# A change to a kernel

A Trainium2 kernel in Tile. Each change is traced through the code before it is run; then its result is given, and at the end why.

## The inputs

From the reference program:

~~~python
D_MODEL = 1024
BATCH = 1
SEQ = 512
DEPTH = 2
N_MIXERS = 2
PLE_DIM = 256
ATT_HEADS = 16
ATT_HEAD_DIM = 64
ATT_WIDTH = ATT_HEADS * ATT_HEAD_DIM
QUERY_BLOCK = 128
REC_HEADS = 8
REC_KEY_DIM = 128
REC_VAL_DIM = 128
REC_WIDTH = REC_HEADS * REC_KEY_DIM
REC_VWIDTH = REC_HEADS * REC_VAL_DIM
CHUNK = 64
N_ATT_LAYERS = (DEPTH + 1) // 2
N_REC_LAYERS = DEPTH // 2
EPS = 1e-6
kernel_name = "fox_hgrn2_interleaved_hybrid"
_drawn_inputs = setup_inputs
def setup_inputs(seed: int = 0) -> dict:
    key = jax.random.key(seed)
    ks = jax.random.split(key, 14)
    nrm = jax.random.normal
    D = D_MODEL
    return {
        "x": nrm(ks[0], (BATCH, SEQ, D), jnp.float32),
        "p": nrm(ks[1], (DEPTH, BATCH, SEQ, PLE_DIM), jnp.float32),
        "norm_pre": 1.0 + 0.05 * nrm(ks[2], (DEPTH, D), jnp.float32),
        "norm_post": 1.0 + 0.05 * nrm(ks[3], (DEPTH, D), jnp.float32),
        "att_w_in": nrm(ks[4], (N_ATT_LAYERS, D, 4 * ATT_WIDTH + ATT_HEADS), jnp.float32) * D ** -0.5,
        "att_b_f": jax.random.uniform(ks[5], (N_ATT_LAYERS, ATT_HEADS), jnp.float32, 1.0, 6.0),
        "att_w_out": nrm(ks[6], (N_ATT_LAYERS, ATT_WIDTH, D), jnp.float32) * ATT_WIDTH ** -0.5,
        "rec_w_in": nrm(ks[7], (N_REC_LAYERS, D, 2 * REC_WIDTH + 2 * REC_VWIDTH), jnp.float32) * D ** -0.5,
        "rec_lb": 1.0 + 0.1 * nrm(ks[8], (DEPTH, REC_WIDTH), jnp.float32),
        "rec_out_norm": 1.0 + 0.05 * nrm(ks[9], (N_REC_LAYERS, REC_VAL_DIM), jnp.float32),
        "rec_w_out": nrm(ks[10], (N_REC_LAYERS, REC_VWIDTH, D), jnp.float32) * REC_VWIDTH ** -0.5,
        "ple_w_proj": nrm(ks[11], (DEPTH, PLE_DIM, D), jnp.float32) * PLE_DIM ** -0.5,
        "ple_w_gate": nrm(ks[12], (DEPTH, D, D), jnp.float32) * D ** -0.5,
    }
def setup_inputs(seed=0):
    import zlib
    import numpy as np
    out = dict(_drawn_inputs(seed))
    spreads = {}
    factors = {}
    for name, (base, spread) in spreads.items():
        noise = np.random.default_rng([zlib.crc32(name.encode()), seed]).standard_normal(out[name].shape)
        drawn = base * np.exp(spread * noise) if base else spread * noise
        out[name] = __import__('jax').numpy.asarray(drawn.astype(out[name].dtype))
    for name, factor in factors.items():
        out[name] = (out[name] * factor).astype(out[name].dtype)
    return out
~~~

## The kernel

This version passes the check below. Parts that the changes do not touch are left out, as marked.

~~~python
from contextlib import ExitStack, nullcontext
from functools import partial
from itertools import islice
import concourse.bass as bass
import concourse.tile as tile
from concourse import mybir
from concourse.masks import make_identity, make_causal_mask
from concourse._compat import with_exitstack
F32 = mybir.dt.float32
F32R = mybir.dt.float32r
BF16 = mybir.dt.bfloat16
U8 = mybir.dt.uint8
AF = mybir.ActivationFunctionType
ALU = mybir.AluOpType
AX = mybir.AxisListType.X
PE, DVE = mybir.EngineType.PE, mybir.EngineType.DVE
PSUM = bass.MemoryType.PSUM
P = 128
S = 512
D = 1024
KT = D // P
NT = S // P
EPS = 1e-6
NEG = -1e30
LB_MIN = 0.34
NWAKE = 9
LEAD = 6
REC = [(4, 4, 8)] * 6 + [(4, 4, 5), (3, 3, 9)]
FILL_END = (2, 2, 2, 0, 2, 0, 2, 0, 2, 3, 1, 1, 0, 0)
EARLY, LATE = (0, 1, 2), (3, 4, 5, 6, 7)
C_NPRE = (0, 8)
C_NPOST = (16, 24)
C_LB0, C_LB1 = 32, 40
C_OG = 48
C_BF = 49
NVEC = 50
@with_exitstack
def tile_fox_hgrn2(
    ctx: ExitStack,
    tc: tile.TileContext,
    xT: bass.AP,
    pT: bass.AP,
    vec: bass.AP,
    wfl: bass.AP,
    wA0: bass.AP,
    wB0: bass.AP,
    wA1: bass.AP,
    wB1: bass.AP,
    wo: bass.AP,
    wgC: bass.AP,
    wgA: bass.AP,
    wpl: bass.AP,
    out: bass.AP,
):
    nc = tc.nc
    ve, ac, gp, pe = nc.vector, nc.scalar, nc.gpsimd, nc.tensor
    const = ctx.enter_context(tc.tile_pool(name="const", bufs=1))
    big = ctx.enter_context(tc.tile_pool(name="big", bufs=1))
    wp = ctx.enter_context(tc.tile_pool(name="wp", bufs=3))
    tmp = ctx.enter_context(tc.tile_pool(name="tmp", bufs=2))
    small = ctx.enter_context(tc.tile_pool(name="small", bufs=4))
    ps = ctx.enter_context(tc.tile_pool(name="ps", bufs=4, space=PSUM))
    def psA():
        return ps.tile([P, S], F32, name="psA", tag="A", bufs=2)
    def psB():
        return ps.tile([P, S], F32, name="psB", tag="B", bufs=6)
    vecs = const.tile([P, NVEC], F32, name="vecs")
    nc.sync.dma_start(vecs, vec)
    idle = const.tile([P, S], BF16, name="idle")
    ve.memset(idle, 0.0)
    seed = const.tile([P, 1], F32, name="seed")
# ... lines 72 to 74 left out
    for _ in range(NWAKE):
        pe.matmul(out=wake, lhsT=idle[:, 0:P], rhs=idle, start=True, stop=True)
    ident = const.tile([P, P], F32, name="ident")
    make_identity(nc, ident)
    cmask = const.tile([P, S], BF16, name="cmask")
    gp.memset(cmask, 0.0)
    make_causal_mask(nc, cmask[:, S - P:S], -NEG)
    ones1 = const.tile([P, 1], F32, name="ones1")
    gp.memset(ones1, 1.0)
    mhalf = const.tile([P, NT], F32, name="mhalf")
    gp.memset(mhalf, -0.5)
    def col(c):
        return vecs[:, c:c + 1]
    def first(on=True):
        return tc.high_priority() if on else nullcontext()
    def fetch(ap):
        raw = wp.tile([P, D], F32, name="w_raw", tag="w_raw")
        nc.sync.dma_start(raw, ap)
        return raw
    def load_w(ap, dst=None, raw=None, eng=ve):
        if raw is None:
            raw = fetch(ap)
        if dst is None:
            dst = (wp.tile([P, D], F32R, name="w_hi", tag="w_hi", bufs=2),
                   wp.tile([P, D], F32R, name="w_lo", tag="w_lo", bufs=2))
        hi, lo = dst
        if isinstance(hi, list):
            for i in range(2):
                split(hi[i], lo[i], raw[:, i * S:(i + 1) * S], eng)
        else:
            split(hi, lo, raw, eng)
        return hi, lo
    def kcols(w, k):
        if isinstance(w, list):
            return w[k // 4][:, k % 4 * P:(k % 4 + 1) * P]
        return w[:, k * P:(k + 1) * P]
    def three(out_ps, sta, mov, start, stop):
        pe.matmul(out=out_ps, lhsT=sta[0], rhs=mov[0], start=start, stop=False)
        pe.matmul(out=out_ps, lhsT=sta[1], rhs=mov[0], start=False, stop=False)
        pe.matmul(out=out_ps, lhsT=sta[0], rhs=mov[1], start=False, stop=stop)
    def steps(o, w, src, done):
        for k in range(KT):
            three(o, (kcols(w[0], k), kcols(w[1], k)), (src[0][k], src[1][k]), k == 0, k == KT - 1)
            if k == KT - 1:
                done(o)
            yield
    def lin_a(w, src, alloc=psA):
        o = alloc()
        for _ in steps(o, w, src, lambda o: None):
            pass
        return o
    class Fill:
        def __init__(self):
            self.gens = []
        def add(self, *gens):
            self.gens.extend(gens)
        def run(self, n=1000):
            while n and self.gens:
                try:
                    next(self.gens[0])
                    n -= 1
                except StopIteration:
                    self.gens.pop(0)
    def lin_c(ws, src):
        banks = [psA(), psA(), psB(), psB()]
        for k in range(KT):
            (hi, lo), j = ws[k // 2], k % 2
            cs = [slice(j * S + o * P, j * S + (o + 1) * P) for o in range(4)]
            for b, c in zip(banks, cs):
                pe.matmul(out=b, lhsT=hi[:, c], rhs=src[0][k], start=k == 0, stop=False)
                pe.matmul(out=b, lhsT=lo[:, c], rhs=src[0][k], start=False, stop=False)
            for b, c in zip(banks, cs):
                pe.matmul(out=b, lhsT=hi[:, c], rhs=src[1][k], start=False, stop=k == KT - 1)
        return banks
    def lin_b_tok(chunks, src, half, ready=(), between=None, at=0):
        banks = [psA(), psA(), psB(), psB()] if half % 2 == 0 else [psB() for _ in range(4)]
        for kp in range(4):
            w = ready[kp] if kp < len(ready) else None
            if not isinstance(w, tuple):
                w = load_w(chunks[kp], raw=w)
            for j in range(2):
                k = 2 * kp + j
                f = slice(j * 512, (j + 1) * 512)
                for t in range(NT):
                    c = slice(t * P, (t + 1) * P)
                    three(banks[t], (src[0][k][:, c], src[1][k][:, c]), (w[0][:, f], w[1][:, f]), k == 0, k == KT - 1)
            if between and kp == at:
# ... lines 162 to 164 left out
    def t2(name, dt=F32):
        turn[0] = (turn[0] + 1) % turn[1]
        return tmp.tile([P, S], dt, name=name, tag=f"t2{turn[0]}", bufs=1)
    class Stat:
        def __init__(self):
            self.acc = tmp.tile([P, S], F32, name="ss_acc", tag="ss_acc", bufs=1)
            self.n = 0
            self.rest = self.part = None
        def add(self, src, last=False):
            if self.n == 0:
                ac.activation(out=self.acc, in_=src, func=AF.Square)
            else:
                sq = t2("sq")
                with first(last):
                    ac.activation(out=sq, in_=src, func=AF.Square)
                if last:
                    self.part = sq
                else:
                    ve.tensor_tensor(out=self.acc, in0=self.acc, in1=sq, op=ALU.add)
            self.n += 1
        def mean(self, src, rest):
            ss = psB()
            for t in range(NT):
                pe.matmul(out=ss[:, t:t + 1], lhsT=src[:, t * P:(t + 1) * P], rhs=ones1, start=True, stop=True)
            ms = small.tile([P, NT], F32, name="ms", tag="ms")
            if rest is None:
                ve.tensor_scalar(out=ms, in0=ss[:, 0:NT], scalar1=1.0 / D, scalar2=EPS, op0=ALU.mult, op1=ALU.add)
            else:
                ve.scalar_tensor_tensor(out=ms, in0=ss[:, 0:NT], scalar=1.0 / D, in1=rest, op0=ALU.mult, op1=ALU.add)
            return ms
        def most(self):
            self.rest = self.mean(self.acc, None)
        def rstd(self):
            ms = self.mean(self.part or self.acc, self.rest)
            r = small.tile([P, NT], F32, name="rs", tag="rs")
            gp.tensor_tensor(out=r, in0=ms, in1=mhalf, op=ALU.pow)
            return r
    def spread(r, copy=True):
        rb = psB()
        for t in range(NT):
            pe.matmul(out=rb[:, t * P:(t + 1) * P], lhsT=r[:, t:t + 1].broadcast_to([P, P]), rhs=ident, start=True, stop=True)
        if not copy:
            return rb
        rs = tmp.tile([P, S], F32, name="rbc", tag="rbc", bufs=1)
        ac.copy(rs, rb)
        return rs
    def slots(tag, dt=F32R, ks=range(KT)):
        return [big.tile([P, S], dt, name=f"{tag}{k}", tag=f"{tag}{k}") for k in ks]
    def pair_big(tag):
        return slots(tag + "h"), slots(tag + "l")
    def split(dst_hi, dst_lo, src, eng=ve):
        ins = ac.copy(dst_hi, src)
        eng.tensor_tensor(out=dst_lo, in0=src, in1=dst_hi.bitcast(F32), op=ALU.subtract)
        return ins
    def split_scaled(dst_hi, dst_lo, src, s):
        if isinstance(s, float):
            ins = ac.mul(dst_hi, src, s)
        else:
            ins = ac.activation(out=dst_hi, in_=src, func=AF.Copy, scale=s)
        ve.scalar_tensor_tensor(out=dst_lo, in0=src, scalar=s, in1=dst_hi.bitcast(F32), op0=ALU.mult, op1=ALU.subtract)
        return ins.ins
    def scaled_norm(dst, k, src, gcol, rb):
        un = t2("un")
        ve.scalar_tensor_tensor(out=un, in0=src, scalar=col(gcol + k), in1=rb, op0=ALU.mult, op1=ALU.mult)
        split(dst[0][k], dst[1][k], un)
    class Ahead:
        def __init__(self, layer, y, ple):
            self.st = self.zg = None
            self.layer, self.y, self.ple = layer, y, ple
            self.begun = []
        def load(self, o, dst=None, eng=ve):
            self.begun.append(self.out(o, load_w(wo[self.layer, o], dst, eng=eng)))
        def room(self, mem):
            self.mem = mem
        def load1(self):
            self.load(1, (self.mem[0][0:2], self.mem[1][0:2]), gp if self.layer == 0 else ve)
        def load_emb(self, part):
            raw = fetch((pT[self.layer], wpl[self.layer, 0], wpl[self.layer, 1])[part])
            for k in range(2):
                b = 2 + 2 * part + k
                split(self.mem[0][b], self.mem[1][b], raw[:, k * S:(k + 1) * S], gp if self.layer == 0 else ve)
        def embed(self, o, done):
            hi, lo = self.mem
            b = psB()
            c = slice(o % 4 * P, (o % 4 + 1) * P)
            for k in range(2):
                w = 4 + o // 4 * 2 + k
                three(b, (hi[w][:, c], lo[w][:, c]), (hi[2 + k], lo[2 + k]), k == 0, k == 1)
                if k == 1:
                    done(b)
                yield
        def early(self, o):
            yield from self.embed(o, lambda b: ac.copy(self.ple(o), b))
        def out(self, o, w=None):
            w = w or load_w(wo[self.layer, o])
            yield from steps(psB() if o in (2, 3) else psA(), w, self.y, lambda b: self.evac(o, b))
        def evac(self, o, b):
            self.st.add(b, last=o == KT - 1)
            with first(o == KT - 1):
                ac.activation(out=self.zg[o], in_=b, func=AF.Copy, scale=col(C_NPOST[self.layer] + o))
    def layer_tail(layer, h, ah, zg, last=False):
        st = ah.st = Stat()
        ah.zg, hm = zg, ah.mem
        for g in ah.begun:
            for _ in g:
                pass
        for o in range(len(ah.begun), KT - 1):
            eng = gp if not last and o == len(ah.begun) else ve
            for _ in ah.out(o, load_w(wo[layer, o], eng=eng)):
                pass
        eb = []
        fill = Fill()
        fill.add(*[ah.embed(o, eb.append) for o in LATE])
        with tc.manual_schedule(engines={PE}):
            for _ in ah.out(KT - 1):
                pass
            st.most()
            fill.run(2)
            with first():
                rs = st.rstd()
            fill.run(4)
            with first():
                rb = spread(rs, copy=False)
            fill.run()
        ws = [load_w(wgC[layer, c]) for c in range(2)]
        raws = [fetch(wgC[layer, c]) for c in range(2, 4)]
        def low(k):
            ve.tensor_tensor(out=hm[1][k], in0=h[k], in1=hm[0][k].bitcast(F32), op=ALU.subtract)
        with tc.manual_schedule(engines={DVE}):
            for k in range(KT):
                with first():
                    t = t2("zn")
                    ve.tensor_tensor(out=t, in0=rb, in1=zg[k], op=ALU.mult)
                    ve.tensor_tensor(out=h[k], in0=h[k], in1=t, op=ALU.add)
                    ac.copy(hm[0][k], h[k])
                    if k:
                        low(k - 1)
                if k in (4, 6):
                    ws.append(load_w(None, raw=raws[k // 2 - 2]))
            with first():
                low(KT - 1)
        for o, b in zip(LATE, eb):
            ac.copy(ah.ple(o), b)
        def gated(o, b, f=slice(0, S)):
            sg = t2("sgm")[:, f]
            ac.activation(out=sg, in_=b[:, f], func=AF.Sigmoid)
            ve.tensor_tensor(out=sg, in0=sg, in1=ah.ple(o)[:, f], op=ALU.mult)
            ve.tensor_tensor(out=h[o][:, f], in0=h[o][:, f], in1=sg, op=ALU.add)
            if last:
                nc.sync.dma_start(out[o][:, f], h[o][:, f])
            else:
                nxt(o)
        if not last:
            xg = pair_big("b2")
            stn = Stat()
            def nxt(o):
                split_scaled(xg[0][o], xg[1][o], h[o], col(C_NPRE[1] + o))
                stn.add(h[o])
        banks = lin_c(ws, hm)
        ws = [load_w(wgA[layer, o]) for o in range(2)]
        for o, b in enumerate(banks):
            gated(o, b)
        for o in range(4, KT):
            w = ws.pop(0)
            if last and o == KT - 1:
                for i in range(2):
                    f = slice(i * S // 2, (i + 1) * S // 2)
                    b = psA()
                    for k in range(KT):
                        three(b[:, f], (kcols(w[0], k), kcols(w[1], k)), (hm[0][k][:, f], hm[1][k][:, f]), k == 0, k == KT - 1)
                    gated(o, b, f)
            else:
                b = lin_a(w, hm)
                if o + 2 < KT:
                    ws.append(load_w(wgA[layer, o - 2]))
                gated(o, b)
        return None if last else (xg, stn)
    h = slots("h", F32)
    xg = pair_big("b2")
    st = Stat()
    w_raw = wp.tile([P, D], F32, name="w_raw", tag="w_raw")
    w_first = (wp.tile([P, D], F32R, name="w_hi", tag="w_hi", bufs=2),
               wp.tile([P, D], F32R, name="w_lo", tag="w_lo", bufs=2))
    ready = [w_first]
    made_x = []
    for k in range(KT):
        if k < 2:
            f = slice(k * S, (k + 1) * S)
            nc.sync.dma_start(w_raw[:, f], wB0[0][:, f])
        nc.sync.dma_start(h[k], xT[:, k, :])
        made_x.append(split_scaled(xg[0][k], xg[1][k], h[k], col(C_NPRE[0] + k)))
        if k < 2:
            ve.tensor_copy(w_first[0][:, f], w_raw[:, f])
            ve.tensor_tensor(out=w_first[1][:, f], in0=w_raw[:, f], in1=w_first[0][:, f].bitcast(F32), op=ALU.subtract)
        if k in (3, 5):
            ready.append(fetch(wB0[k // 2]))
    v = [s.rearrange("p (h two d) -> p h two d", two=2, d=64) for s in slots("b3h") + slots("b3l")]
    def evac_v(half, banks):
        for t in range(NT):
            bv = banks[t].rearrange("p (h d) -> p h d", d=64)
            for q in range(2):
                d = v[4 * t + 2 * half + q]
                split_scaled(d[:, :, 0, :], d[:, :, 1, :], bv[:, 4 * q:4 * q + 4, :], r0[:, t:t + 1])
    def squares():
        with tc.issue_after(made_x[3]):
            for k in range(KT):
                st.add(h[k])
    banks = lin_b_tok(wB0[0:4], xg, 0, ready, squares, 2)
    r0 = st.rstd()
    rb = []
    banks1 = lin_b_tok(wB0[4:8], xg, 1, between=lambda: rb.append(spread(r0)))
    evac_v(0, banks)
    u = pair_big("b1")
    for k in range(KT):
        scaled_norm(u, k, h[k], C_NPRE[0], rb[0])
    evac_v(1, banks1)
    att = ctx.enter_context(ExitStack())
    ap_ = att.enter_context(tc.tile_pool(name="att", bufs=2))
    wf = ap_.tile([P, KT, 16], F32, name="wf", tag="wf", bufs=1)
    nc.sync.dma_start(wf, wfl)
    wfs = ap_.tile([P, KT, P], F32R, name="wfs", tag="PTh")
    ve.memset(wfs.bitcast(F32), 0.0)
    split(wfs[:, :, 0:16], wfs[:, :, 32:48], wf)
    fb = psA()
    for k in range(KT):
# ... lines 390 to 395 left out
    ve.tensor_tensor(out=z, in0=fb[0:nh, :], in1=z, op=ALU.add)
    za = t2("fla")[0:nh, :]
    ve.scalar_tensor_tensor(out=za, in0=z, scalar=-1.0, in1=z, op0=ALU.mult, op1=ALU.max)
    expz = ac.activation(out=za, in_=za, func=AF.Exp, scale=-1.0)
    def vrow(c):
        return vecs[:, c:c + 8]
    with tc.issue_after(expz.ins):
        lbt = const.tile([P, 8], F32, name="lbt")
        oml = const.tile([P, 8], F32, name="oml")
        e0 = const.tile([P, 8], F32, name="e0")
        e1 = const.tile([P, 8], F32, name="e1")
        mx = const.tile([P, 8], F32, name="mx")
        ve.tensor_tensor(out=mx, in0=vrow(C_LB0), in1=vrow(C_LB1), op=ALU.max)
        ve.tensor_tensor(out=e0, in0=vrow(C_LB0), in1=mx, op=ALU.subtract)
        ve.tensor_tensor(out=e1, in0=vrow(C_LB1), in1=mx, op=ALU.subtract)
        ac.activation(out=e0, in_=e0, func=AF.Exp)
        ac.activation(out=e1, in_=e1, func=AF.Exp)
        ve.tensor_tensor(out=mx, in0=e0, in1=e1, op=ALU.add)
        ve.reciprocal(out=mx, in_=mx)
        ve.tensor_tensor(out=e0, in0=e0, in1=mx, op=ALU.mult)
        ve.tensor_tensor(out=e1, in0=e1, in1=mx, op=ALU.mult)
        ve.tensor_tensor(out=e1, in0=e0, in1=e1, op=ALU.add)
        ve.tensor_tensor(out=lbt, in0=e1, in1=e0, op=ALU.subtract)
        ve.tensor_scalar(out=oml, in0=lbt, scalar1=-1.0, scalar2=1.0, op0=ALU.mult, op1=ALU.add)
    ac.activation(out=za, in_=za, func=AF.Ln, bias=1.0)
    ve.scalar_tensor_tensor(out=z, in0=z, scalar=0.0, in1=za, op0=ALU.min, op1=ALU.subtract)
# ... lines 422 to 424 left out
    ve.tensor_tensor_scan(out=ccum, data0=onesr, data1=z, initial=0.0, op0=ALU.mult, op1=ALU.add)
    ch = ap_.tile([P, S], F32R, name="ch", tag="qh", bufs=1)[0:nh, :]
    cl = ap_.tile([P, S], F32R, name="cl", tag="ql", bufs=1)[0:nh, :]
    split(ch, cl, ccum)
    cc = ap_.tile([2 * nh, S], F32R, name="cc", bufs=1)
    nc.sync.dma_start(cc[0:2 * nh:2, :].bitcast(F32), ch.bitcast(F32))
# ... lines 431 to 433 left out
    def out_gate(o):
        ac.activation(out=gs[o], in_=lin_a(wg[o] if o < 2 else load_w(wA0[16 + o]), u), func=AF.Silu)
    for o in range(KT - 1):
        out_gate(o)
    turn[:] = 0, 2
    one_f = t2("one_f")
    gp.memset(one_f, 0.0)
    gp.memset(one_f[0:2, :], 1.0)
    qB, kB = [], []
    for b in range(2):
        if b == 0:
            qB.append([ap_.tile([P, S], F32R, name=f"qB{hh}", bufs=1) for hh in range(2)])
            kB.append([ap_.tile([P, S], F32R, name=f"kB{hh}", bufs=1) for hh in range(2)])
        else:
            qB.append([tmp.tile([P, S], F32R, name="qB2", tag=f"t2{2 + hh}", bufs=1) for hh in range(2)])
            kB.append([tmp.tile([P, S], F32R, name="kB2", tag=t, bufs=1) for t in ("rbc", "ss_acc")])
        gp.tensor_copy(qB[b][0][64:128, :], one_f[0:64, :])
        gp.tensor_copy(qB[b][1][0:64, :], one_f[0:64, :])
        gp.tensor_copy(kB[b][1][0:64, :], one_f[64:128, :])
    qk = slots("h")
    rows = ((slice(0, 64), slice(64, 128), slice(0, 66), 64), (slice(64, 128), slice(0, 64), slice(0, 128), 0))
    def place(dst, src):
        nc.sync.dma_start(dst.bitcast(F32), src.bitcast(F32))
    def project(pr):
        b = pr % 2
        qks[pr] = [(qk[4 * b + 2 * hh], qk[4 * b + 2 * hh + 1]) for hh in range(2)]
        qh = ap_.tile([P, S], F32R, name="qh", bufs=1)
        ql = ap_.tile([P, S], F32R, name="ql", bufs=1)
        def done_q(qp):
            with first():
                split_scaled(qh, ql, qp, -0.125)
            for hh, (qA, kA) in enumerate(qks[pr]):
                own, oth, kk, c0 = rows[hh]
                place(qA[own, :], qh[own, :])
                place(qA[oth, :], ql[own, :])
                place(qB[b][hh][own, :], qh[own, :])
                hd = 2 * pr + hh
                place(kB[b][hh][c0:c0 + 2, :], cc[2 * hd:2 * hd + 2, :])
        yield from steps(psA(), load_w(wA0[pr]), u, done_q)
        kh = ap_.tile([P, S], F32R, name="kh", bufs=1)
        kl = ap_.tile([P, S], F32R, name="kl", bufs=1)
        def done_k(kp):
            with first():
                made[pr] = split(kh, kl, kp).ins
            for hh, (qA, kA) in enumerate(qks[pr]):
                own, oth, kk, c0 = rows[hh]
                place(kA[own, :], kh[own, :])
                place(kA[oth, :], kh[own, :])
                place(kB[b][hh][own, :], kl[own, :])
        yield from steps(psA(), load_w(wA0[8 + pr]), u, done_k)
    qks = {}
    made = {}
# ... lines 486 to 488 left out
    def score(pr, hh, qt):
        own, oth, kk, c0 = rows[hh]
        qA, kA = qks[pr][hh]
        W = (qt + 1) * P
        qs = slice(qt * P, W)
        sc = psB()
        pe.matmul(out=sc[:, :W], lhsT=qA[:, qs], rhs=kA[:, :W], start=True, stop=False)
        pe.matmul(out=sc[:, :W], lhsT=qB[pr % 2][hh][kk, qs], rhs=kB[pr % 2][hh][kk, :W], start=False, stop=True)
        nm = small.tile([P, 1], F32, name="nm", tag="nm", bufs=6)
        pp = ap_.tile([P, S], F32, name="pp", tag="pp", bufs=3)
        ve.tensor_tensor_reduce(out=pp[:, :W], in0=sc[:, :W], in1=cmask[:, S - W:S], op0=ALU.add, op1=ALU.min, scale=1.0, scalar=-NEG, accum_out=nm)
        den = small.tile([P, 1], F32, name="den", tag="den", bufs=6)
        ac.activation(out=pp[:, :W], in_=pp[:, :W], func=AF.Exp, bias=nm, scale=-1.0, accum_out=den)
        rden = small.tile([P, 1], F32, name="rden", tag="rden", bufs=6)
        ve.reciprocal(out=rden, in_=den)
        ve.tensor_scalar(out=pp[:, :W], in0=pp[:, :W], scalar1=rden, scalar2=None, op0=ALU.mult)
        pps[pr, hh, qt] = pp
    def flip(pr, hh, qt):
        own, oth, kk, c0 = rows[hh]
        if qt == 0:
            PTs[pr, hh] = (ap_.tile([P, 13, P], F32R, name="PTh", tag="PTh"),
                       ap_.tile([P, 13, P], F32R, name="PTl", tag="PTl"))
# ... lines 511 to 513 left out
        for kt in range(qt + 1):
            pe.transpose(out=tp[:, kt * P:(kt + 1) * P], in_=pp[:, kt * P:(kt + 1) * P], identity=ident)
        bl = slice(qt, qt + 3 * qt + 1, 3)
        tv = tp.rearrange("p (b t) -> p b t", t=P)[:, 0:qt + 1, :]
        split(PTh[:, bl, :], PTl[:, bl, :], tv)
    def values(pr, hh):
        own, oth, kk, c0 = rows[hh]
        PTh, PTl = PTs.pop((pr, hh))
        av = psB()
        hd = 2 * pr + hh
        for kt in range(NT):
            o = av[:, kt * P:]
            bl = slice(4 * kt, 3 * kt + NT)
            vhl = v[4 * kt + hd // 4][:, hd % 4, :, :].rearrange("p two d -> p (two d)")
            pe.matmul(out=o, lhsT=vhl, rhs=PTh[:, bl, :], start=kt == 0, stop=False)
            pe.matmul(out=o, lhsT=vhl, rhs=PTl[:, bl, :], start=False, stop=kt == NT - 1)
        if hh == 0:
            gated_t[0] = t2("gated")
        gated = gated_t[0]
        ac.copy(gated[own, :], av[64:128, :])
        ve.tensor_tensor(out=gated[own, :], in0=av[0:64, :], in1=gated[own, :], op=ALU.add)
        if hh == 1:
            a[1].extend(slots("b2l", F32R, [pr]))
            ve.tensor_tensor(out=gated, in0=gated, in1=gs[pr], op=ALU.mult)
            split(a[0][pr], a[1][pr], gated)
    units = [(pr, hh, qt) for pr in range(8) for qt in range(NT) for hh in range(2)]
    LAG = 3
    N = len(units)
    LOADS = {N - 7: 0, N - 6: 1, N - 5: 3, N - 2: 2}
    fill = Fill()
    ple0 = {}
    def ple_l0(o):
        if o not in ple0:
            ple0[o] = slots("b3l", F32, [o])[0]
        return ple0[o]
    with tc.manual_schedule(engines={PE}):
        fill.add(project(0))
        fill.run()
        out_gate(KT - 1)
        fill.add(*[project(pr) for pr in range(1, 8)])
        fill.run(LEAD)
        for i in range(N + LAG + 1):
            if i == N - 14:
                ah = Ahead(0, a, ple_l0)
                ah.load(0)
            if i == N - 10:
                ah.room(pair_big("b1"))
                fill.add(islice(ah.begun[0], 6), *[ah.early(o) for o in EARLY], islice(ah.begun[0], 1))
            if i in LOADS:
                with tc.issue_after(made[7]):
                    (ah.load1 if LOADS[i] == 3 else partial(ah.load_emb, LOADS[i]))()
                if LOADS[i] == 3:
                    fill.add(islice(ah.begun[1], 7))
            if i < N:
                score(*units[i])
            if LAG <= i < N + LAG:
                flip(*units[i - LAG])
            fill.run(2 if i < N - 10 else FILL_END[i - N + 10])
            if i > LAG and units[i - LAG - 1][2] == NT - 1:
                values(*units[i - LAG - 1][:2])
        fill.run()
    h = slots("h", F32)
    for k in range(KT):
        nc.sync.dma_start(h[k], xT[:, k, :])
    att.close()
    turn[1] = 4
    l1 = ctx.enter_context(tc.tile_pool(name="l1", bufs=1))
    sums = att.enter_context(tc.tile_pool(name="sums", bufs=1))
    TH = S // 2
    SM_D, SM_E, SM_F, SM_G = range(4)
    a_sum = [[sums.tile([P, 4, TH], F32R, name=f"as{q}{k}") for k in range(4)] for q in range(2)]
    def tsum(q, c):
        return (l1, sums)[q].tile([P, D], F32, name=f"tsum{q}{c}", tag=f"tsum{q}{c}")
    def pair(k):
        un = []
        for b in (k, k + 4):
            un.append(t2("un"))
            ac.mul(un[-1], h[b], col(C_NPRE[1] + b))
        a11, a21, a12, a22 = [x[:, i * TH:(i + 1) * TH] for x in un for i in range(2)]
        sm = tsum(1, k % 2).rearrange("p (j t) -> p j t", t=TH)
        ve.tensor_tensor(out=sm[:, SM_D, :], in0=a21, in1=a22, op=ALU.subtract)
        ve.tensor_tensor(out=sm[:, SM_E, :], in0=sm[:, SM_D, :], in1=a11, op=ALU.subtract)
        ve.tensor_tensor(out=sm[:, SM_F, :], in0=a11, in1=a21, op=ALU.subtract)
        ve.tensor_tensor(out=sm[:, SM_G, :], in0=a12, in1=sm[:, SM_E, :], op=ALU.add)
        split(a_sum[0][k], a_sum[1][k], sm)
    xg, st = layer_tail(0, h, ah, slots("b3h", F32))
    lmin = const.tile([P, 1], F32, name="lmin")
    ve.tensor_reduce(out=lmin, in_=lbt, axis=AX, op=ALU.min)
    lps = psB()
    pe.transpose(out=lps[0:1, 0:P], in_=lmin, identity=ident)
    lall = const.tile([1, 1], F32, name="lall")
    ve.tensor_reduce(out=lall, in_=lps[0:1, 0:P], axis=AX, op=ALU.min)
    okt = const.tile([1, 1], mybir.dt.int32, name="okt")
    ve.tensor_scalar(out=okt, in0=lall, scalar1=LB_MIN, scalar2=None, op0=ALU.is_ge)
    ok = nc.values_load(okt, min_val=0, max_val=1)
    it = slots("b3h", F32)
    sg = slots("b3l", F32)
    u = pair_big("b1")
    def operand(kind, k):
        if isinstance(kind, int):
            return [a_sum[q][k][:, kind, :] for q in range(2)]
        row, c = kind
        return [xg[q][k + 4 * c][:, row * TH:(row + 1) * TH] for q in range(2)]
    def product(kind, ws):
        banks = [psB(), psB()]
        for k in range(4):
            w, f = ws[k // 2], slice(k % 2 * S, (k % 2 + 1) * S)
            hi, lo = operand(kind, k)
            for t in range(2):
                c = slice(t * P, (t + 1) * P)
                three(banks[t], (hi[:, c], lo[:, c]), (w[0][:, f], w[1][:, f]), k == 0, k == 3)
        return banks
    def block(i, j, c):
        return wB1[8 + 4 * j + 2 * i + c]
    def more(dst, ap):
        gp.dma_start(dst, ap, accum_op=ALU.add)
        return dst
    CH = range(2)
    def gates(dst):
        def C(i, j, t):
            return dst[2 * (2 * i + t) + j]
        def plus(i, j, bank, src, op=ALU.add):
            for t in CH:
                ve.tensor_tensor(out=C(i, j, t), in0=bank[t], in1=C(*src, t), op=op)
        def end(i, j):
            for t in CH:
                q = 2 * i + t
                ac.activation(out=C(i, j, t), in_=C(i, j, t), func=AF.Silu, scale=r1[:, q:q + 1])
        def loads(raws):
            return [load_w(None, raw=raw) for raw in raws]
        t1 = [tsum(0, c) for c in CH]
        t2s = [tsum(1, c) for c in CH]
# ... lines 646 to 648 left out
        for c in CH:
            more(t1[c], block(0, 1, c))
        p1 = product((0, 0), w)
        w = [load_w(block(1, 0, c)) for c in CH]
# ... lines 653 to 657 left out
        for c in CH:
            nc.sync.dma_start(t2s[c], block(1, 1, c))
            more(t2s[c], t1[c])
        plus(0, 0, p2, (1, 0))
        end(0, 0)
        p3 = product(SM_G, w)
        for c in CH:
            more(b22[c], block(0, 1, c))
        w = loads(t2s)
        p6 = product(SM_E, w)
        for c in CH:
            more(t2s[c], block(1, 0, c))
        w = loads(b22)
        plus(1, 0, p6, (1, 0))
# ... lines 672 to 683 left out
    def evac_tok(half, banks):
        for t in range(NT):
            ac.activation(out=it[2 * t + half], in_=banks[t], func=AF.Copy, scale=r1[:, t:t + 1])
    with tc.manual_schedule(engines={PE}):
        banks = lin_b_tok(wB1[0:4], xg, 0)
        r1 = st.rstd()
        rb = []
        banks1 = lin_b_tok(wB1[4:8], xg, 1, between=lambda: rb.append(spread(r1)))
        evac_tok(0, banks)
        for k in range(4):
# ... lines 694 to 699 left out
    att.close()
    y = pair_big("b2")
    class Head:
        pass
    w_f0 = load_w(wA1[8], [l1.tile([P, D], F32R, name=f"w_f0{q}", tag=f"tsum0{q}") for q in range(2)])
    def general(rp):
        NL = 7
        masks = []
        for lv in range(NL):
            L = 1 << lv
            nb = P // (2 * L)
            mf = rp.tile([P, nb, L], F32, name="mf", tag="mf")
            gp.memset(mf, 1.0)
            gp.affine_select(out=mf, in_=mf, compare_op=ALU.is_ge, fill=0.0, base=0, pattern=[[-2 * L, nb], [0, L]], channel_multiplier=1)
            gp.affine_select(out=mf, in_=mf, compare_op=ALU.is_ge, fill=0.0, base=L - 1, pattern=[[2 * L, nb], [0, L]], channel_multiplier=-1)
            mk = rp.tile([P, NT, 64], U8, name=f"mk{lv}", bufs=1)
            mfl = mf.rearrange("p b l -> p (b l)")
            for c in range(NT):
                ve.tensor_copy(mk[:, c, :], mfl)
            masks.append(mk.rearrange("p c x -> p (c x)"))
        def start(hd):
            H = Head()
            H.hd = hd
            H.hc = slice((hd % 4) * P, (hd % 4 + 1) * P)
            fp = lin_a(w_f0 if hd == 0 else load_w(wA1[8 + hd]), u)
            qp = lin_a(load_w(wA1[hd]), u)
            H.q0 = rp.tile([P, S], F32, name="q0", tag="q0")
            ac.copy(H.q0, qp)
            H.K = rp.tile([P, S], F32, name="K", tag="K", bufs=3)
            ac.activation(out=H.K, in_=fp, func=AF.Sigmoid, scale=-1.0)
            ve.tensor_scalar(out=H.K, in0=H.K, scalar1=oml[:, hd:hd + 1], scalar2=None, op0=ALU.mult)
            f = rp.tile([P, S], F32, name="f", tag="f")
            ac.activation(out=f, in_=fp, func=AF.Sigmoid)
            ve.tensor_scalar(out=f, in0=f, scalar1=oml[:, hd:hd + 1], scalar2=lbt[:, hd:hd + 1], op0=ALU.mult, op1=ALU.add)
            H.Q = rp.tile([P, S], F32, name="Q", tag="Q", bufs=3)
# ... lines 735 to 737 left out
        def diag(H):
            H.ST = rp.tile([P, S], F32, name="ST", tag="ST")
            dg = psB()
            for c in range(NT):
                cs = slice(c * P, (c + 1) * P)
                pe.matmul(out=dg[:, cs], lhsT=H.K[:, cs], rhs=H.q0[:, cs], start=True, stop=True)
            ve.tensor_tensor(out=H.ST.rearrange("p (c t) -> p c t", t=P), in0=dg.rearrange("p (c t) -> p c t", t=P),
                             in1=ident.unsqueeze(1).broadcast_to([P, NT, P]), op=ALU.mult)
        def level(H, lv):
            L = 1 << lv
# ... lines 748 to 760 left out
            nt = rp.tile([P, n2], F32, name="tot", tag=f"tot{lv}")
# ... lines 762 to 765 left out
        def turn(H):
            kt_ps = psB()
            for c in range(NT - 1):
                cs = slice(c * P, (c + 1) * P)
                pe.transpose(out=kt_ps[:, cs], in_=H.K[:, cs], identity=ident)
            H.KTt = rp.tile([P, (NT - 1) * P], F32, name="KTt", tag="KTt")
            ac.copy(H.KTt, kt_ps[:, 0:(NT - 1) * P])
            H.yt = rp.tile([P, NT, P], F32, name="yt", tag="yt")
            H.ssq = small.tile([P, NT], F32, name="ssq", tag="ssq")
            H.state = None
        def chunk(H, c):
            cs = slice(c * P, (c + 1) * P)
            iv = it[2 * c + H.hd // 4][:, H.hc]
            if c < NT - 1:
# ... lines 780 to 785 left out
            if c < NT - 1:
                ns = rp.tile([P, P], F32, name="state", tag="state", bufs=4)
                if H.state is None:
                    ve.tensor_copy(ns, sp[:, 0:P])
                else:
                    ve.scalar_tensor_tensor(out=ns, in0=H.state, scalar=H.tot[:, c:c + 1], in1=sp[:, 0:P], op0=ALU.mult, op1=ALU.add)
                H.state = ns
            sq = rp.tile([P, P], F32, name="osq", tag="osq")
            ac.copy(H.yt[:, c, :], o[:, 0:P])
            ac.activation(out=sq, in_=o[:, 0:P], func=AF.Square, accum_out=H.ssq[:, c:c + 1])
        def finish(H):
            hd = H.hd
            ms = small.tile([P, NT], F32, name="oms", tag="oms")
            ve.tensor_scalar(out=ms, in0=H.ssq, scalar1=1.0 / P, scalar2=EPS, op0=ALU.mult, op1=ALU.add)
            ro = small.tile([P, NT], F32, name="ro", tag="ro")
            gp.tensor_tensor(out=ro, in0=ms, in1=mhalf, op=ALU.pow)
            tp = psB()
            for c in range(NT):
                ve.scalar_tensor_tensor(out=H.yt[:, c, :], in0=H.yt[:, c, :], scalar=ro[:, c:c + 1], in1=sg[2 * c + hd // 4][:, H.hc], op0=ALU.mult, op1=ALU.mult)
                pe.transpose(out=tp[:, c * P:(c + 1) * P], in_=H.yt[:, c, :], identity=ident)
            split_scaled(y[0][hd], y[1][hd], tp, col(C_OG))
# ... lines 807 to 823 left out
    def bounded(rp):
        keep = rp.tile([P, NT, P], U8, name="keep", bufs=1)
        STs = []
        tri = t2("tri")[:, 0:P]
        gp.memset(tri, 1.0)
        gp.affine_select(out=tri, in_=tri, compare_op=ALU.is_ge, fill=0.0, base=0, pattern=[[1, P]], channel_multiplier=-1)
        for c in range(NT):
            ve.tensor_copy(keep[:, c, :], tri)
        for b in range(2):
            z = rp.tile([P, S], F32, name=f"STf{b}", bufs=1)
            gp.memset(z, 0.0)
            STs.append(z)
        zero = rp.tile([P, P], F32, name="zero", bufs=1)
        gp.memset(zero, 0.0)
        def fstart(hd):
            H = Head()
            H.hd = hd
            H.hc = slice((hd % 4) * P, (hd % 4 + 1) * P)
            heads.append(H)
            def done(fp):
                k = rp.tile([P, S], F32, name="k", tag="k")
                ac.activation(out=k, in_=fp, func=AF.Sigmoid, scale=-1.0)
                f = rp.tile([P, S], F32, name="f", tag="f")
# ... lines 847 to 849 left out
                H.t0 = small.tile([P, NT], F32, name="t0", tag="t0")
                m = rp.tile([P, NT, 32], F32, name="m", tag="m")
                ve.tensor_tensor(out=m, in0=fv[:, :, 0:32], in1=fv[:, :, 32:64], op=ALU.mult)
                n = 16
                while n >= 1:
                    ve.tensor_tensor(out=m[:, :, 0:n] if n > 1 else H.t0.unsqueeze(2), in0=m[:, :, 0:n], in1=m[:, :, n:2 * n], op=ALU.mult)
                    n //= 2
                rt0 = small.tile([P, NT], F32, name="rt0", tag="rt0")
                ve.reciprocal(out=rt0, in_=H.t0)
                R = rp.tile([P, S], F32, name="R", tag="R")
                for c in range(NT):
                    cs = slice(c * P, (c + 1) * P)
                    ve.tensor_tensor_scan(out=R[:, cs], data0=f[:, cs], data1=zero, initial=rt0[:, c:c + 1], op0=ALU.mult, op1=ALU.add)
                H.w = small.tile([P, NT - 1], F32, name="wst", tag="wst")
                ve.tensor_tensor(out=H.w, in0=R.rearrange("p (c t) -> p c t", t=P)[:, 0:NT - 1, P - 1], in1=H.t0[:, 1:NT], op=ALU.mult)
                H.R = R
                H.K = rp.tile([P, S], F32, name="K", tag="K")
                for c in range(NT):
                    cs = slice(c * P, (c + 1) * P)
                    ve.reciprocal(out=H.K[:, cs], in_=R[:, cs])
                ve.scalar_tensor_tensor(out=H.K, in0=k, scalar=oml[:, hd:hd + 1], in1=H.K, op0=ALU.mult, op1=ALU.mult)
            yield from steps(psA(), w_f0 if hd == 0 else load_w(wA1[8 + hd]), u, done)
        def fquery(hd):
            H = heads[hd]
            H.Q = rp.tile([P, S], F32, name="Q", tag="Q")
            yield from steps(psA(), load_w(wA1[hd]), u, lambda qp: ve.tensor_tensor(out=H.Q, in0=qp, in1=H.R, op=ALU.mult))
        def products(H):
            H.ST = STs[H.hd % 2]
            g = psB()
            for c in range(NT):
                cs = slice(c * P, (c + 1) * P)
                pe.matmul(out=g[:, cs], lhsT=H.K[:, cs], rhs=H.Q[:, cs], start=True, stop=True)
            with first():
                ve.copy_predicated(H.ST, keep.rearrange("p c t -> p (c t)"), g)
            kt_ps = psB()
            for c in range(NT - 1):
                cs = slice(c * P, (c + 1) * P)
                pe.transpose(out=kt_ps[:, cs], in_=H.K[:, cs], identity=ident)
            H.KTt = rp.tile([P, (NT - 1) * P], F32, name="KTt", tag="KTt")
            with first():
                ac.copy(H.KTt, kt_ps[:, 0:(NT - 1) * P])
        def vals(H, c):
            return it[2 * c + H.hd // 4][:, H.hc]
        def states(H):
            sp = psB()
            H.state = []
            for c in range(NT - 1):
                cs = slice(c * P, (c + 1) * P)
                pe.matmul(out=sp[:, cs], lhsT=H.KTt[:, cs], rhs=vals(H, c), start=True, stop=True)
            t = sp[:, 0:P]
            for c in range(NT - 1):
                with first():
                    if c:
                        prev, part = t, sp[:, c * P:(c + 1) * P]
                        t = rp.tile([P, P], F32, name="sum", tag="sum")
                        if c == 1:
                            ve.tensor_tensor(out=t, in0=part, in1=H.state[0], op=ALU.add)
                        else:
                            ve.scalar_tensor_tensor(out=t, in0=prev, scalar=H.w[:, c - 1:c], in1=part, op0=ALU.mult, op1=ALU.add)
                    ns = rp.tile([P, P], F32, name="state", tag="state", bufs=6)
                    ac.activation(out=ns, in_=t, func=AF.Copy, scale=H.w[:, c:c + 1])
                H.state.append(ns)
        def outputs(H):
            H.o = psB()
            H.ssq = small.tile([P, NT], F32, name="ssq", tag="ssq")
            for c in range(NT):
                cs = slice(c * P, (c + 1) * P)
                tc.keep_in_program_order(pe.matmul(out=H.o[:, cs], lhsT=H.ST[:, cs], rhs=vals(H, c), start=True, stop=c == 0))
                if c:
                    tc.keep_in_program_order(pe.matmul(out=H.o[:, cs], lhsT=H.Q[:, cs], rhs=H.state[c - 1], start=False, stop=True))
            for c in range(NT):
                sq = rp.tile([P, P], F32, name="osq", tag="osq")
                with first():
                    ac.activation(out=sq, in_=H.o[:, c * P:(c + 1) * P], func=AF.Square, accum_out=H.ssq[:, c:c + 1])
        def finish(H):
            hd = H.hd
            ms = small.tile([P, NT], F32, name="oms", tag="oms")
            ve.tensor_scalar(out=ms, in0=H.ssq, scalar1=1.0 / P, scalar2=EPS, op0=ALU.mult, op1=ALU.add)
            ro = small.tile([P, NT], F32, name="ro", tag="ro")
            gp.tensor_tensor(out=ro, in0=ms, in1=mhalf, op=ALU.pow)
            yt = rp.tile([P, NT, P], F32, name="yt", tag="yt")
            tp = psB()
            for c in range(NT):
                cs = slice(c * P, (c + 1) * P)
                with first():
                    ve.scalar_tensor_tensor(out=yt[:, c, :], in0=H.o[:, cs], scalar=ro[:, c:c + 1], in1=sg[2 * c + hd // 4][:, H.hc], op0=ALU.mult, op1=ALU.mult)
            for c in range(NT):
                cs = slice(c * P, (c + 1) * P)
                pe.transpose(out=tp[:, cs], in_=yt[:, c, :], identity=ident)
            with first():
                split_scaled(y[0][hd], y[1][hd], tp, col(C_OG))
        heads = []
        ah = Ahead(1, y, ple_l1)
        with tc.manual_schedule(engines={PE}):
            fill = Fill()
            fill.add(fstart(0), fquery(0), fstart(1))
            fill.run()
            for hd in range(8):
                H = heads[hd]
                if hd < 7:
                    fill.add(fquery(hd + 1))
                if hd < 6:
                    fill.add(fstart(hd + 2))
                products(H)
                fill.run(REC[hd][0])
                if hd == 6:
                    ah.load(0)
                if hd:
                    finish(heads[hd - 1])
                states(H)
                fill.run(REC[hd][1])
                if hd == 6:
                    ah.room(u)
                    for part in range(2):
                        ah.load_emb(part)
                    ah.load1()
                    fill.add(*[ah.early(o) for o in EARLY], islice(ah.begun[0], 7), islice(ah.begun[1], 7))
                outputs(H)
                fill.run(REC[hd][2])
            ah.load_emb(2)
            finish(heads[7])
        return ah
    def ple_l1(o):
        return sg[2 * o if o < 4 else 2 * o - 7]
    with tc.If(ok > 0) as cmp:
        with tc.tile_pool(name="rec", bufs=2) as rp:
            ah = bounded(rp)
        layer_tail(1, h, ah, it, last=True)
    with cmp.Else():
        with tc.tile_pool(name="rec", bufs=2) as rp:
            general(rp)
        ah = Ahead(1, y, ple_l1)
        ah.load(0)
        ah.room(u)
        ah.load1()
        for part in range(3):
            ah.load_emb(part)
        for o in EARLY:
            for _ in ah.early(o):
                pass
        layer_tail(1, h, ah, it, last=True)
_INS = ["xT", "pT", "vec", "wfl", "wA0", "wB0", "wA1", "wB1", "wo", "wgC", "wgA", "wpl"]
def _lay_a(w):
    import numpy as np
    n = w.shape[1] // 128
    return np.ascontiguousarray(w.reshape(8, 128, n, 128).transpose(2, 1, 0, 3)).reshape(n, 128, 1024)
def _lay_b(w):
    import numpy as np
    kp, n = w.shape[0] // 256, w.shape[1] // 512
    return np.ascontiguousarray(w.reshape(kp, 2, 128, n, 512).transpose(3, 0, 2, 1, 4)).reshape(n * kp, 128, 1024)
def kernel(x, p, norm_pre, norm_post, att_w_in, att_b_f, att_w_out, rec_w_in, rec_lb,
           rec_out_norm, rec_w_out, ple_w_proj, ple_w_gate):
    import numpy as np
    import concourse.bacc as bacc
    from concourse.bass_utils import run_bass_kernel_spmd
    f = {k: np.asarray(v) for k, v in dict(
        x=x, p=p, norm_pre=norm_pre, norm_post=norm_post, att_w_in=att_w_in, att_b_f=att_b_f,
        att_w_out=att_w_out, rec_w_in=rec_w_in, rec_lb=rec_lb, rec_out_norm=rec_out_norm,
        rec_w_out=rec_w_out, ple_w_proj=ple_w_proj, ple_w_gate=ple_w_gate).items()}
    wi0, wi1 = f["att_w_in"][0], f["rec_w_in"][0]
    vec = np.zeros((128, NVEC), f["norm_pre"].dtype)
    for layer in range(2):
        vec[:, C_NPRE[layer]:C_NPRE[layer] + 8] = f["norm_pre"][layer].reshape(8, 128).T
        vec[:, C_NPOST[layer]:C_NPOST[layer] + 8] = f["norm_post"][layer].reshape(8, 128).T
    vec[:, C_LB0:C_LB0 + 8] = f["rec_lb"][0].reshape(8, 128).T
    vec[:, C_LB1:C_LB1 + 8] = f["rec_lb"][1].reshape(8, 128).T
# ... lines 1016 to 1019 left out
    data = {
        "xT": np.ascontiguousarray(f["x"][0].T.reshape(8, 128, 512).transpose(1, 0, 2)),
        "pT": np.ascontiguousarray(f["p"][:, 0].transpose(0, 2, 1).reshape(2, 2, 128, 512).transpose(0, 2, 1, 3)).reshape(2, 128, 1024),
        "vec": vec,
        "wfl": np.ascontiguousarray(wi0[:, 4096:].reshape(8, 128, 16).transpose(1, 0, 2)),
        "wA0": np.concatenate([_lay_a(wi0[:, 0:1024]), _lay_a(wi0[:, 1024:2048]), _lay_a(wi0[:, 3072:4096])]),
# ... lines 1026 to 1035 left out
    for name in _INS:
        a = data[name]
        arrays[f"in_{name}_dram"] = a
        args.append(nc.dram_tensor(f"in_{name}_dram", a.shape, mybir.dt.from_np(a.dtype), kind="ExternalInput").ap())
    args.append(nc.dram_tensor("out_0_dram", (8, 128, 512), F32, kind="ExternalOutput").ap())
# ... lines 1041 to 1046 left out
~~~

## The check

Each version is built for the chip and then run in the instruction-level simulator with its race detector on. The run must end, and the outputs must be finite and agree with the reference within bounds. A version can fail by a data race, a semaphore race, a deadlock, NaN or inf, wrong values, a read of memory that it has not written, or a refusal by the build. The simulator fills memory that was never written with NaN and refuses most reads of bytes that still belong to an earlier tile. Tile gives a tile its slot at its first write; tiles of one tag take their slots in the order in which the code first writes them, while other ready work may be reordered; a deadlock over slots is found when the kernel is built. The race detector takes semaphore waits and drains, with what follows from them, as order. Queue order serves between TensorE's matmuls and transposes, except in the row-tile case below; on another engine it does not order a compute instruction's write after an earlier compute instruction's read, whatever the distance. It also counts as data races, when nothing orders them, two engines on one PSUM bank and 32-partition quadrant, reads included; two matmuls from different row tiles of one tiling mode into one bank and quadrant; and two Pool instructions in which different Q7 cores both read or both write the same 16 partitions, the cores being counted from each operand's start partition. A wait on an engine's compute instruction covers its earlier compute instructions. Most reads of SBUF or PSUM bytes last written under another tensor's name are refused, padding included.

## Change 1, to the kernel above

~~~diff
--- before.py
+++ after.py
@@ -1,5 +1,4 @@
 from contextlib import ExitStack, nullcontext
-from functools import partial
 from itertools import islice
 import concourse.bass as bass
 import concourse.tile as tile
@@ -25,7 +24,7 @@
 LB_MIN = 0.34
 NWAKE = 9
 LEAD = 6
-REC = [(4, 4, 8)] * 6 + [(4, 4, 5), (3, 3, 9)]
+REC = [(4, 4, 8)] * 6 + [(4, 4, 5), (3, 3, 10)]
 FILL_END = (2, 2, 2, 0, 2, 0, 2, 0, 2, 3, 1, 1, 0, 0)
 EARLY, LATE = (0, 1, 2), (3, 4, 5, 6, 7)
 C_NPRE = (0, 8)
@@ -236,13 +235,14 @@
             self.begun.append(self.out(o, load_w(wo[self.layer, o], dst, eng=eng)))
         def room(self, mem):
             self.mem = mem
-        def load1(self):
-            self.load(1, (self.mem[0][0:2], self.mem[1][0:2]), gp if self.layer == 0 else ve)
+        def more(self, o):
+            f = slice(2 * o - 2, 2 * o)
+            self.load(o, (self.mem[0][f], self.mem[1][f]))
         def load_emb(self, part):
             raw = fetch((pT[self.layer], wpl[self.layer, 0], wpl[self.layer, 1])[part])
             for k in range(2):
                 b = 2 + 2 * part + k
-                split(self.mem[0][b], self.mem[1][b], raw[:, k * S:(k + 1) * S], gp if self.layer == 0 else ve)
+                split(self.mem[0][b], self.mem[1][b], raw[:, k * S:(k + 1) * S])
         def embed(self, o, done):
             hi, lo = self.mem
             b = psB()
@@ -272,17 +272,19 @@
             eng = gp if not last and o == len(ah.begun) else ve
             for _ in ah.out(o, load_w(wo[layer, o], eng=eng)):
                 pass
+            if o < 6:
+                ah.load_emb(o - 3)
         eb = []
         fill = Fill()
-        fill.add(*[ah.embed(o, eb.append) for o in LATE])
+        fill.add(*[ah.early(o) for o in EARLY], *[ah.embed(o, eb.append) for o in LATE])
         with tc.manual_schedule(engines={PE}):
             for _ in ah.out(KT - 1):
                 pass
             st.most()
-            fill.run(2)
+            fill.run(4)
             with first():
                 rs = st.rstd()
-            fill.run(4)
+            fill.run(6)
             with first():
                 rb = spread(rs, copy=False)
             fill.run()
@@ -539,7 +541,7 @@
     units = [(pr, hh, qt) for pr in range(8) for qt in range(NT) for hh in range(2)]
     LAG = 3
     N = len(units)
-    LOADS = {N - 7: 0, N - 6: 1, N - 5: 3, N - 2: 2}
+    LOADS = {N - 9: 1, N - 5: 2}
     fill = Fill()
     ple0 = {}
     def ple_l0(o):
@@ -558,12 +560,14 @@
                 ah.load(0)
             if i == N - 10:
                 ah.room(pair_big("b1"))
-                fill.add(islice(ah.begun[0], 6), *[ah.early(o) for o in EARLY], islice(ah.begun[0], 1))
+                fill.add(islice(ah.begun[0], 6))
             if i in LOADS:
                 with tc.issue_after(made[7]):
-                    (ah.load1 if LOADS[i] == 3 else partial(ah.load_emb, LOADS[i]))()
-                if LOADS[i] == 3:
-                    fill.add(islice(ah.begun[1], 7))
+                    ah.more(LOADS[i])
+                if LOADS[i] == 1:
+                    fill.add(islice(ah.begun[1], 6), islice(ah.begun[0], 1), islice(ah.begun[1], 1))
+                else:
+                    fill.add(islice(ah.begun[2], 7))
             if i < N:
                 score(*units[i])
             if LAG <= i < N + LAG:
@@ -960,13 +964,11 @@
                 fill.run(REC[hd][1])
                 if hd == 6:
                     ah.room(u)
-                    for part in range(2):
-                        ah.load_emb(part)
-                    ah.load1()
-                    fill.add(*[ah.early(o) for o in EARLY], islice(ah.begun[0], 7), islice(ah.begun[1], 7))
+                    for o in range(1, 3):
+                        ah.more(o)
+                    fill.add(*[islice(g, 7) for g in ah.begun])
                 outputs(H)
                 fill.run(REC[hd][2])
-            ah.load_emb(2)
             finish(heads[7])
         return ah
     def ple_l1(o):
@@ -981,12 +983,8 @@
         ah = Ahead(1, y, ple_l1)
         ah.load(0)
         ah.room(u)
-        ah.load1()
-        for part in range(3):
-            ah.load_emb(part)
-        for o in EARLY:
-            for _ in ah.early(o):
-                pass
+        for o in range(1, 3):
+            ah.more(o)
         layer_tail(1, h, ah, it, last=True)
 _INS = ["xT", "pT", "vec", "wfl", "wA0", "wB0", "wA1", "wB1", "wo", "wgC", "wgA", "wpl"]
 def _lay_a(w):
~~~

### Trace

1. The diff, in its order.
 - The `partial` import goes; its only use goes with it.
 - `REC[7]` becomes `(3, 3, 10)`: one more PE filler step in the last recurrent head.
 - `load1` becomes `more(o)`: weights of `wo[layer, o]` go to `mem[..][2o-2:2o]`, split with `ve`. `load_emb` also uses `ve`.
 - `layer_tail`: `load_emb(o - 3)` after `out(o)` for o < 6; `early` for 0, 1, 2 joins the tail's fill; the runs become 4 and 6 (psB banks, `ple` tiles).
 - Attention tail: `LOADS = {N - 9: 1, N - 5: 2}`, with a new filler order over `begun[0..2]`.
 - `bounded`: at hd 6, `more(1)` and `more(2)` into `u`; the fill is seven steps of each begun output. The final `load_emb(2)` goes.
 - The Else branch: `more(1)`, `more(2)`, with no embedding work.

2. Do the `mem` indices fit? `more(1)` takes tiles 0 and 1, `more(2)` takes tiles 2 and 3. `load_emb(0)` writes `b = 2 + 2 * part + k`, which is 2 and 3 too; parts 1 and 2 write 4 to 7. `layer_tail` first drains every generator in `ah.begun`, so the last read of tiles 2 and 3 (`begun[2]`, k = 7) is issued before `load_emb(0)` rewrites the same tile objects. Tile tracks that write after read. `len(ah.begun)` is 3, so the loop runs o = 3..6 and loads parts 0, 1, 2. Every embedding tile is written before `ah.early(0)` reads it. `kcols` on a two-tile list uses `w[k // 4]`, indices 0 and 1. This closes.

3. Attention tail, N = 64. Projections 1..7 give 7 × 16 = 112 steps; `LEAD` 6 plus 2 per trip over i = 0..52 is 112. So `made[7]` exists at i = 52, before the first use at i = 55, and all reads of the old `u` are issued before the new `b1` tiles are first written at i = 55.
 Is any `a[..][k]` read before it is made? `values(pr, 1)` runs at i = 8·pr + 11: pr = 5 at 51, pr = 6 at 59, pr = 7 at 67. `FILL_END` from i = 54 is 2,2,2,0,2,0,2,0,2,3,1,1,0,0. `begun[0]` k = 0..5 runs at i = 54..56. `begun[1]` k = 0..5 runs at 58, 60, 62. At i = 63 come `begun[0]` k = 6, `begun[1]` k = 6 and `begun[2]` k = 0. The k = 6 operands date from i = 59. `begun[2]` k = 6 comes in the final `fill.run()`. k = 7 is left to `layer_tail`, after i = 67. `begun[1]` starts at i = 58 with weights loaded at 55; `begun[2]` starts at 63 with weights loaded at 59. This closes.

4. PSUM in the attention tail: `begun[0]` and `begun[1]` hold the two psA banks, which the finished projections no longer need. `begun[2]` holds one psB from i = 63. Five remain for the last score, the flips and values, which release their banks in turn. No cycle shows in the printed lines; part of `flip` is left out.

5. psB in the `manual_schedule` block of `layer_tail`, in PE order: ss, e0, e1, ss, e2, L3, L4, rb, L5, L6, L7. The ss banks are read by `ms`, and e0..e2 are released by the `ac.copy` in `early`. The long-lived ones are L3..L7 and rb: six banks against bufs=6. The LATE copies and the `zn` reads need no further bank, so `lin_c` gets its two afterwards. `ple_l1(0..2)` is sg 0, 2, 4, last read in `finish(3)`. This closes.

6. The recurrent fill in `bounded`. Before the loop the list is emptied by `fill.run()`. Each hd in 0..5 adds `fquery` and `fstart`, 16 steps, and runs 4 + 4 + 8 = 16. At hd 6 only `fquery(7)` is added, 8 steps, and the first two runs use 4 + 4 = 8. So `u` has no reader left to issue when `more(1)` and `more(2)` overwrite its tiles 0..3, and the fill list holds only the new entries afterwards. `StopIteration` pops an entry without lowering `n`.
 The total is 3 × 7 = 21 steps; the runs are 5 + 3 + 3 + 10 = 21. The count matches the changed constant.

7. The count matches, but does each step come after its operand? Step k of `begun[0]` executes `three(..., (src[0][k], src[1][k]), ...)` with `src = y`. The only writer of `y[..][hd]` in `bounded` is `split_scaled(y[0][hd], y[1][hd], tp, col(C_OG))` in `finish`, and `finish(heads[hd-1])` is called at hd, after `fill.run(REC[hd][0])`.
 - hd 6: `finish(5)` is issued, so y[0..5] are written. `fill.run(5)` after `outputs` issues `begun[0]` k = 0, 1, 2, 3, 4. Good.
 - hd 7: `products(H)`, then `fill.run(3)`: `begun[0]` k = 5, `begun[0]` k = 6, then `begun[1]` k = 0.
 - Only then does `if hd: finish(heads[hd - 1])` issue `finish(6)`, which writes y[..][6].
 So the k = 6 step names y[0][6] and y[1][6] before any instruction has written them.

8. Did the older filler protect this? It placed six `early` steps in front: five ran at hd 6. At hd 7 the first run did the sixth and then k = 0, 1, the next did k = 2, 3, 4 after `finish(6)`, and the run of 9 did k = 5, 6 and `begun[1]` k = 0..6. Removing those six steps moved k = 6 ahead of `finish(6)`.

9. Can anything reorder the read behind the write? The scheduler derives dependencies from accesses in traced order. The read is traced first, so it gets no read-after-write edge; the later write would get a write-after-read edge instead. `tc.manual_schedule(engines={PE})` also keeps PE in program order, and the transposes that feed `tp` in `finish(6)` are PE work after this matmul. `y = pair_big("b2")` makes fresh tiles with no writer for index 6 elsewhere in `bounded`, and a tile gets its slot at its first write. The bytes under tag b2 last belonged to `xg`. The access therefore meets a tile never written, or another tile's bytes, on every schedule.

10. Is this branch run? `lbt` is the layer-1 share of a two-way softmax of values 1 ± 0.1, near 0.5. Reaching 0.34 needs a difference of about -0.66, over four and a half deviations of 0.14, so `ok` is very likely 1. The branch is built either way. The Else branch drains y only after `general`, so it has no such problem.

11. Weighing: steps 2 to 5 close. Step 7 is certain, with three matmuls reading y[..][6] before `finish(6)`. The forecast is a read of memory that was never written. A builder refusal of a slotless tile is the nearest alternative form of the same fault, with NaN or wrong values behind it.

Verdict before the run: it reads memory that it has not written, or goes out of bounds (chance of passing: 3 in 100).

### Result

The version read memory that it had not written, or went out of bounds.

~~~text
RuntimeError: Attempt to read data for sbuf tensor b2h6_4403 (id: 837) accessed memory that's potentially conflicting with
  - b2h6_3397 (line 211, id: 675)
~~~

## Trying a fix

Step 7 found it: the k = 6 step of `begun[0]` at hd 7 reads y[0][6], the message's b2h6_4403, before `finish(heads[6])` writes it. The bytes still belong to b2h6_3397, likely `xg`'s tile. The repair must queue only k = 0..5 steps before that finish.

~~~diff
--- before.py
+++ after.py
@@ -967,5 +967,5 @@
                     for o in range(1, 3):
                         ah.more(o)
-                    fill.add(*[islice(g, 7) for g in ah.begun])
+                    fill.add(*[islice(g, 6) for g in ah.begun[:2]], *[islice(g, 1) for g in ah.begun[:2]], islice(ah.begun[2], 7))
                 outputs(H)
                 fill.run(REC[hd][2])
~~~

The runs stay 5, 3, 3, 10 against 21 steps. Before `finish(6)` only `begun[0]` k = 0..5 and `begun[1]` k = 0, 1 are issued; both k = 6 steps and all of `begun[2]` fall in the run of 10. `begun[0]` and `begun[1]` hold the two psA banks, as before, and `begun[2]` one psB bank. The remaining risk is a fault in the second tail that the refused read hid. Chance of passing: 91 in 100.

The patched version passed the check.

The pass confirms that with `begun[0]` and `begun[1]` stopped at six steps, no early read of y[..][6] is left, and shows no second fault on the path that the check runs; the patched version was not run on a chip. The patch cures the fault: the reads now follow `finish(6)`. It adds no wait beyond the true dependency and keeps all 21 steps and every part of the change. It gives up only running the k = 6 step of `begun[0]` before `begun[1]` starts; that step still comes before the k = 6 step of `begun[1]`. The attention tail already splits its steps this way.

## Why change 1 failed

The deciding rule comes from the code and the message: a consumer traced before its producer gets no dependency on it, and the read meets the former tile's bytes. Before the change, the six `early` steps at the front of the list protected these lines: they kept both k = 6 steps in the last run of head 7.

On a chip (not run) PE would, by the code's order, multiply with old `xg` values and give a wrong output projection for output blocks 0.

The trace in hindsight. The forecast was right. Step 7 decided it, with step 6 showing that the fill list holds only the new entries and step 9 excluding a reordering that would save the read. Step 8 names the older protection. Recounted, 21 steps against 5 + 3 + 3 + 10, 112 projection steps and the trips 54 to 63 all hold.

The open doubt of step 4 about PSUM banks is settled as far as build and simulator go: the failing version was already built without a deadlock, and the patched version passed with the same attention tail. The failure also bears out step 10: in the Else branch every output step is traced after `general` (part of it is left out), whose `finish` writes y, so the refused read points to `bounded`.

To carry over. When filler steps are removed or reordered in a hand-scheduled software pipeline, matching totals is not enough: count which step index each partial run reaches and check that the producer of that index has already been issued.
